# A change to a kernel

A Trainium2 kernel in raw Bass for eight cores. Each change is traced through the code before it is run; then its result is given, and at the end why.

## The inputs

From the reference program:

~~~python
D_MODEL = 1024
BATCH = 1
SEQ = 512
DEPTH = 2
GRID_W = 64
CTX_LEN = 256
N_MIXERS = 4
MIX_CONV = 0
MIX_POOL = 1
MIX_MLA = 2
MIX_CHUNK = 3
BRANCH = D_MODEL
EPS = 1e-6
CONV_WIDTH = 31
POOL_WINDOWS = (2, 4, 8, 16)
POOL_GROUP = BRANCH // len(POOL_WINDOWS)
MLA_HEADS = D_MODEL // 128
MLA_NOPE = 128
MLA_ROPE = 64
MLA_V = 128
MLA_Q_RANK = 3 * D_MODEL // 8
MLA_KV_RANK = D_MODEL // 4
MLA_KVC = MLA_KV_RANK + MLA_ROPE
MLA_SCALE = (MLA_NOPE + MLA_ROPE) ** -0.5
ROPE_THETA = 10000.0
Q_BLOCK = 128
CHUNK = 128
CHUNK_GROUPS = 8
CHUNK_GC = BRANCH // CHUNK_GROUPS
DEPTH_2 = 1
SB_HEADS = 16
SB_HEAD_DIM = 64
SB_WIDTH = SB_HEADS * SB_HEAD_DIM
RET_HEADS = 4
RET_QK_DIM = 256
RET_V_DIM = 2 * RET_QK_DIM
RET_QK_WIDTH = RET_HEADS * RET_QK_DIM
RET_V_WIDTH = RET_HEADS * RET_V_DIM
N_BRANCH = 2
BLOCK = 128
D_FF = -(-8 * D_MODEL // (3 * 256)) * 256
ROPE_BASE = 10000.0
N_MOD = 6
IN_WIDTH = 3 * SB_WIDTH + 2 * RET_QK_WIDTH + 2 * RET_V_WIDTH + N_BRANCH * D_MODEL
def setup_inputs(seed=0):
    out = dict(first_inputs(seed))
    for name, value in second_inputs(seed + 1).items():
        if name != "x":
            out[name + "_2"] = value
    return out
def setup_inputs(seed=0):
    import zlib
    import numpy as np
    out = dict(_drawn_inputs(seed))
    spreads = {}
    factors = {'norm_g': 3.2,
     'b_mod': 5.792,
     'cv_db': 8.0,
     'cv_ln_g': 7.122,
     'cv_ln_b': 8.0,
     'pl_scale': 5.311,
     'g_norm1_2': 13.561,
     'b_branch_2': 62.926,
     'g_norm2_2': 13.07,
     'g_final_2': 8.145}
    for name, (base, spread) in spreads.items():
        noise = np.random.default_rng([zlib.crc32(name.encode()), seed]).standard_normal(out[name].shape)
        drawn = base * np.exp(spread * noise) if base else spread * noise
        out[name] = jnp.asarray(drawn.astype(out[name].dtype))
    for name, factor in factors.items():
        out[name] = (out[name] * factor).astype(out[name].dtype)
    return out
~~~

## The kernel

This version passes the check below. Parts that the changes do not touch are left out, as marked.

~~~python
from contextlib import ExitStack
import numpy as np
import concourse.bass as bass
from concourse import mybir
P = 128
N_CORES = 8
D = 1024
T = 512
OWN = T // N_CORES
KB = D // P
TB = T // P
TILE_W = 256
# ... lines 13 to 25 left out
GROUPS = 4
# ... lines 27 to 35 left out
N_SB = N_POOL_OUT + 4
WIDE = ("sk", "sv", "rk")
STEPS = ("own_h", "late", "late_sum", "late_turn", "pick_h", "split", "scores", "after", "attend", "gain2", "rope", "gates", "ret_scores", "turn_h", "mix_h", "drain", "head_squares",
         "head_norm", "norm2", "final")
def plan():
    items = [("pick_h",), ("sk", 0), ("own_h",), ("sv", 0), ("late_sum", 3), ("sq", 0), ("late_turn", 8), ("split", 2), ("sq", 1), ("br", 0), ("scores", 0), ("late", 2)]
    fill = [("br", 1), ("br", 2), ("br", 3), ("rg", 0), ("rg", 1), ("rg", 2)]
    for g in range(GROUPS - 1):
        items += [("split", 2 * g + 3), ("late", 2), ("sk", g + 1), ("late", 2), ("after", g), fill[2 * g], ("attend", g)]
        items += [("split", 2 * g + 4), ("late", 2), ("sv", g + 1), fill[2 * g + 1], ("late_sum", 4 + g), ("scores", g + 1), ("late_turn", 9 + g)]
        items += [("late", 2)] if g < 2 else []
    items += [("rope",), ("gain2",), ("split", 9), ("rk", 0), ("after", 3), ("rq", 0), ("attend", 3), ("gates", "br")]
    items += [("split", 10), ("rk", 1), ("psb", 0), ("rq", 1), ("rg", 3), ("ret_scores", 0), ("split", 11), ("rk", 2), ("psb", 1)]
    items += [("rk", 3), ("ret_scores", 1), ("ret_scores", 2), ("turn_h", 0), ("ret_scores", 3)] + [("turn_h", q) for q in range(1, 4)]
# ... lines 50 to 57 left out
PLAN = plan()
TILES = [(item, part) for item in PLAN if item[0] not in STEPS for part in range(1 if item[0] in WIDE else 2)]
N_TILES = N_SB + len(TILES)
TILE_NO = {item: N_SB + i for i, (item, part) in enumerate(TILES) if part == 0}
WIDE_NO = {item: w for w, item in enumerate(i for i in PLAN if i[0] in WIDE)}
WIDE_TILE = [TILE_NO[item] for item in WIDE_NO]
PARTS = {"pret": 2, "ffo": 3}
def unit_of(item):
    return item[:2] if item[0] in PARTS else item
def is_first(item):
    return item[0] not in PARTS or item[2] == 0
def is_last(item):
    return item[0] not in PARTS or item[2] == PARTS[item[0]] - 1
UNIT_NO = {}
for _item in PLAN:
    if _item[0] not in WIDE and _item[0] not in STEPS and is_last(_item):
        UNIT_NO[unit_of(_item)] = len(UNIT_NO)
N_BANKS = 4
UNIT_BANK, UNIT_BEFORE, _in_bank = {}, {}, {}
for _item in PLAN:
    _u = unit_of(_item)
    if _item[0] not in WIDE and _item[0] not in STEPS and is_first(_item):
        _order = sorted(range(N_BANKS if UNIT_NO[_u] >= UNIT_NO[("rv", 0)] else 2), key=lambda i: _in_bank.get(i, -1))
        if _item[0] == "sq":
            _order = [2 + _item[1]]
        UNIT_BANK[_u], UNIT_BEFORE[_u] = _order[0], _in_bank.get(_order[0])
        _in_bank[_order[0]] = UNIT_NO[_u]
OWN_KB = KB // 2
def own_blocks(item, part):
    kb = FFB - 2 * KB if item[0] == "ffo" and is_last(item) else KB
    return min(OWN_KB, kb - OWN_KB * part)
def tile_floats(n):
    if n < N_SB or TILES[n - N_SB][0][0] in WIDE:
        return KB * TILE_W
    return own_blocks(*TILES[n - N_SB]) * 2 * TILE_W
RAW_SLOTS = 17
# ... lines 94 to 104 stand in the diff
def chunk_tile(chunk):
    return 2 + (chunk - N_FIRST) // 4
def raw_slot(n):
    return RAW_SLOT[n]
DMA_LOW = tuple(range(N_CONV + 3, N_CONV + 12))
RAW_USE, RAW_BEFORE = [], []
_uses = {}
for _n in range(N_TILES):
    _slot = raw_slot(_n)
    RAW_BEFORE.append(_uses[_slot][-1] if _slot in _uses else None)
    _uses.setdefault(_slot, []).append(_n)
    RAW_USE.append(len(_uses[_slot]))
MOD_G = 512
N_MOD_GROUPS = 12 * D // MOD_G
MOD_CHUNKS = 4
N_CHUNKS = MOD_CHUNKS * N_MOD_GROUPS
FIRST_GROUPS = 4
N_FIRST = MOD_CHUNKS * FIRST_GROUPS
FIRST_RING = 8
CHUNK_RING = 3
EARLY_RING = 5
MOD_SETS = ((0, 1), (1, 1), (2, 1), (3, 1), (4, 2), (6, 4), (10, 2), (12, 4), (16, 2), (18, 2), (20, 2), (22, 2))
MAX_SET = 4
M_CONV_GATE, M_POOL_NORM, M_POOL_GATE, M_MIX_NORM = (i + 1 for i in range(4, 8))
LATE_GROUP = 10
N_EARLY = MOD_CHUNKS * LATE_GROUP
N_LATE = N_CHUNKS - N_EARLY
def reads_of(g):
    return MOD_CHUNKS * g if g <= LATE_GROUP else N_EARLY + (g - LATE_GROUP) // 2
def set_of(g):
    return max(i for i, (first, _) in enumerate(MOD_SETS) if first <= g)
PAD_C = 31
PAD_W = 2 * PAD_C + 1
COLS = {}
_at = 0
for _name, _n in (("norm_g", 16), ("b_mod", 48), ("b_ada", 48), ("cv_db", 8), ("cv_ln_g", 8),
# ... lines 141 to 143 left out
    _at += _n
# ... lines 145 to 152 left out
def build_program(nc, w_stream, mod_stream, x_in, cols_in, const_in, rope_in, own_in, decay_in, out):
    with ExitStack() as ctx:
# ... lines 155 to 160 left out
        def sem(name):
            return ctx.enter_context(nc.semaphore(name))
        K = 1024
# ... lines 164 to 234 left out
        sbk = blocks(place("sbk", v1, 2 * T, F32), T)
# ... lines 236 to 244 left out
        rk = [blocks(place(f"rk_{i}", v1 + 4 * K * i, 2 * T, F32), T) for i in range(2)]
# ... lines 246 to 259 left out
        ps = ctx.enter_context(nc.psum_tensor("ps", [P, 2, 2, T], F32))
        at_ps = ctx.enter_context(nc.psum_tensor("at_ps", [P, 4, T], F32))
        ps_tok = ps[:, :, :, :].rearrange("p s m (h c) -> p s (m h) c", c=TILE_W)
        own_ps = [ps[:, s, m, 0:TILE_W] for s in (1, 0) for m in range(2)]
# ... lines 264 to 268 left out
        hk_banks = [[at_ps[:, r, :] for r in range(2)] if q == 2 else [ps[:, 0, r, :] for r in range(2)] for q in range(4)]
# ... lines 270 to 307 left out
        kv_first, kv_second, sbq_done = sem("kv_first_half"), sem("kv_second_half"), sem("sbq_done")
        z_done, stick_step, stick_ln = sem("z_done"), sem("stick_step"), sem("stick_ln")
        sp_split, after_done, a_exp = sem("sp_split"), sem("after_done"), sem("a_exp")
# ... lines 311 to 359 left out
        GRP_OUT = [ps[:, 0, m, :] for m in range(2)] + [at_ps[:, i, :] for i in range(4)] + [ps[:, 1, m, :] for m in range(2)]
        HALF = (slice(0, TILE_W), slice(TILE_W, T))
        def last_out(n, h):
            return [ps[:, out_bank(n), m, 0:TILE_W] if h == 0 else at_ps[:, 1 + m, 0:TILE_W] for m in range(2)]
        def last_stat(n, h):
            return at_ps[:, 0, 0:TILE_W] if h == 0 else ps[:, out_bank(n), 0, TILE_W:T]
        def raw_free(engine, n):
            if n < N_SB:
                split_done(engine, n)
            elif n in WIDE_TILE:
                split_done(engine, N_SB + WIDE_TILE.index(n))
            else:
                engine.wait_ge(tile_done, n + 1)
        slot_opens = {2: (h_lo_ready, 8 * 4), 3: (h_lo_ready, 8 * 5), 4: (h_lo_ready, 8 * 5), 5: (x_picked, N_CORES), 6: (x_picked, N_CORES)}
        slot_opens |= {i: (tile_done, TILE_NO[("rk", 2 + i % 2)] + 1) for i in range(7, 11)}
        slot_opens |= {i: (hk_turned, KB) for i in range(11, 15)}
        slot_opens |= {15: (s_decayed, RET_HEADS), 16: (mix_done, KB // 2)}
        block = ctx.enter_context(nc.Block())
        @block.sync
        def _(sp):
            sp.dma_start(cols[:, :], cols_in).then_inc(cols_in_s, 16)
            sp.dma_start(x_sb[:, 0:2, :], x_in[:, 0:2, :]).then_inc(x_in_s[0], 16)
            sp.dma_start(c_stage[:, :], const_in).then_inc(const_in_s, 16)
            for i in range(1, 4):
                sp.dma_start(x_sb[:, 2 * i:2 * i + 2, :], x_in[:, 2 * i:2 * i + 2, :]).then_inc(x_in_s[i], 16)
            def first_half(n):
                sp.dma_start(raw_at[n][:, 0:1024], w_stream[n, :, 0:1024]).then_inc(first_w_in[n], 16)
            def second_half(n):
                sp.dma_start(raw_at[n][:, 1024:2048], w_stream[n, :, 1024:2048]).then_inc(w_landed[n], 16)
            first_half(0)
            for c in range(N_FIRST):
                if c == 2 * MOD_CHUNKS:
                    first_half(1)
                if c == 3 * MOD_CHUNKS:
                    second_half(0)
                    second_half(1)
                if c >= FIRST_RING:
                    sp.wait_ge(mod_read, c - FIRST_RING + 1)
                sp.dma_start(first_slot(c), mod_stream[c // MOD_CHUNKS, c % MOD_CHUNKS]).then_inc(first_in[c % FIRST_RING], 16)
# ... lines 399 to 405 stand in the diff
                sp.dma_start(raw_at[slot][:, 0:floats], w_stream[n, :, 0:floats]).then_inc(w_landed[slot], 16)
            def load_chunk(c):
                slot = (c - N_FIRST) % EARLY_RING
                if c >= N_FIRST + EARLY_RING:
                    sp.wait_ge(mod_read, c - EARLY_RING + 1)
                else:
                    sp.wait_ge(mods_ready, FIRST_GROUPS)
                sp.dma_start(early_chunk[slot], mod_stream[c // MOD_CHUNKS, c % MOD_CHUNKS]).then_inc(chunk_in[slot], 16)
            load(2)
            load(3)
            for c in range(N_FIRST, N_FIRST + EARLY_RING):
                load_chunk(c)
            for n in range(4, N_TILES):
                load(n)
                for c in range(N_FIRST, N_EARLY - EARLY_RING):
                    if chunk_tile(c) == n - 2:
                        load_chunk(c + EARLY_RING)
        @block.gpsimd
        def _(pool):
            nc.gpsimd.memset(csil[:, :, :], 0.0).then_inc(csil_zeroed, 1)
            nc.gpsimd.memset(one_col[:, :], 0.0).then_inc(one_col_done, 1)
            pool.wait_ge(one_col_done, 1)
            nc.gpsimd.memset(one_col[:, PAD_C:PAD_C + 1], 1.0).then_inc(one_col_done, 1)
            for i, n in enumerate(DMA_LOW):
                pool.wait_ge(w_negated, i + 1)
                pool.dma_start(w_lo[:, n % 2].bitcast(F32), w_raw[:, n % 2], accum_op=ALU.add).then_inc(lo_added[n % 2], 16)
            for c in range(N_EARLY, N_CHUNKS):
                slot = (c - N_FIRST) % CHUNK_RING
                if c >= N_EARLY + CHUNK_RING:
                    pool.wait_ge(late_step, c - CHUNK_RING - N_EARLY + 1)
                else:
                    pool.wait_ge(mod_read, N_EARLY)
                pool.dma_start(mod_chunk[:, slot], mod_stream[c // MOD_CHUNKS, c % MOD_CHUNKS]).then_inc(late_in[slot], 16)
        @block.tensor
        def _(pe):
            def three(out_ap, a_hi, a_lo, b_hi, b_lo, start, stop, inc=None):
# ... lines 442 to 444 left out
                if inc is not None:
# ... lines 446 to 449 left out
            def tile(n, slot, src_hi, src_lo, before_block=None, ks=range(KB), first=True, last=True, finish=True,
# ... lines 451 to 454 left out
                if before_block is None:
# ... lines 456 to 458 left out
                for i, (m, k) in enumerate(steps):
                    if before_block is not None and m == 0:
                        before_block(k)
                    if quarter is not None and i and i % every == 0:
# ... lines 463 to 465 left out
                    three(ps[:, bank, m, :], w_hi[:, slot, k, c], w_lo[:, slot, k, c], src_hi[:, k, :], src_lo[:, k, :],
                          first and k == ks[0], last and k == ks[-1], inc)
                if quarter is not None:
                    quarter(True)
            def tile_lows_last(n, quarter, src_hi=h_hi, src_lo=h_lo):
                bank, slot = out_bank(n), n % 2
                high_done(pe, n)
                steps = [(m, k) for m in range(2) for k in range(KB)]
                for i, (m, k) in enumerate(steps):
# ... lines 475 to 477 left out
                    for part in (src_hi, src_lo):
                        nc.tensor.matmul(ps[:, bank, m, :], w_hi[:, slot, k, c], part[:, k, :], start=k == 0 and part is src_hi, stop=False,
                                         skip_group_check=True)
                split_done(pe, n)
                for i, (m, k) in enumerate(steps):
# ... lines 483 to 485 left out
                    last = nc.tensor.matmul(ps[:, bank, m, :], w_lo[:, slot, k, c], src_hi[:, k, :], start=False, stop=k == KB - 1,
# ... lines 487 to 514 left out
            def tile_by_halves(u, n, slot, between, m_done, amid=None):
                for h in range(2):
                    if h and amid is not None:
                        amid()
                    for k in range(KB):
                        pe.wait_ge(*((h_lo_ready, 8 * FILL[u] + k + 1) if h else (lo_half, 8 * (u - 2) + k + 1)))
                        for m in range(2):
                            c = slice(P * m, P * m + P)
                            three(ps[:, 0, m, HALF[h]], w_hi[:, slot, k, c], w_lo[:, slot, k, c], h_hi[:, k, HALF[h]], h_lo[:, k, HALF[h]],
# ... lines 524 to 533 left out
            def mod_step(c):
# ... lines 535 to 540 left out
                else:
                    slot, use = (c - N_FIRST) % EARLY_RING, (c - N_FIRST) // EARLY_RING
                    chunk = early_chunk[slot]
                    pe.wait_ge(chunk_in[slot], 16 * use + 16)
# ... lines 545 to 585 left out
            def late_quarters(n, quarter=None):
                count = [0]
                def step(last=False):
                    if quarter is not None:
# ... lines 590 to 623 left out
            def first_block(n, k):
# ... lines 625 to 630 left out
                for m in range(2):
                    c = slice(P * m, P * m + P)
                    three(ps[:, n, m, :], w_hi[:, n, k, c], w_lo[:, n, k, c], h_hi[:, k, :], h_lo[:, k, :], k == 0, k == KB - 1,
# ... lines 634 to 650 left out
            def conv_taps(j):
                pe.wait_ge(y_ready, 2 * j + 2)
                pe.wait_ge(diag_ready, 2 * j + 2)
                if j:
                    pe.wait_ge(conv_step, CONV_BEFORE[j])
                for m in range(2):
                    for i in range(PE_TAPS[j]):
                        t = CONV_W - PE_TAPS[j] + i
                        last = nc.tensor.matmul(at_ps[:, 1 + m, :], diag[:, diag_at[j % 2] + PE_TAPS[j] * m + i, :],
                                                ypad[:, m, t:t + T], start=(i == 0), stop=(i == PE_TAPS[j] - 1),
                                                skip_group_check=True)
                    last.then_inc(pe_taps_done, 1)
                    if m == 0 and mod_at[1] < set_of(LATE_GROUP) and mod_at[0] == MOD_CHUNKS * sum(MOD_SETS[mod_at[1]]):
                        mod_turn(mod_at[1])
                        mod_at[1] += 1
            def conv_sums(ks):
                for k in ks:
                    pe.wait_ge(conv_step, CONV_BEFORE[k // 2 + 1] - 1 + k % 2)
                    nc.tensor.matmul(at_ps[:, 0, :], mean_m[:, :], y_sb[:, k, :], start=(k == 0), stop=(k == KB - 1),
                                     skip_group_check=True).then_inc(conv_summed, 1)
            def third_ready(k):
                if k == 0:
                    pe.wait_ge(a_copied, 1)
                    pe.wait_ge(first_w_hi, 3)
                    pe.wait_ge(first_w_lo, 3)
                elif k == 4:
                    split_ready(2)
            for j in range(1, 4):
                for n in (N_CONV + 2 * j, N_CONV + 2 * j + 1):
                    if n in DMA_LOW:
                        tile_lows_last(n, mod_quarter)
                    else:
                        tile(n, n % 2, h_hi, h_lo, third_ready, quarter=mod_quarter)
                conv_taps(j - 1)
            tile_lows_last(N_CONV + 8, mod_quarter)
            conv_taps(3)
# ... lines 687 to 697 stand in the diff
            tile(N_CONV + 11, 1, h_hi, h_lo, quarter=square_all, every=2)
            update_tiles(N_CONV_OUT, 1, 2, src_hi=g_hi, src_lo=g_lo, ready=h_block(1))
            split_ready(N_POOL)
            tile_by_halves(2, N_POOL, 0, lambda: late_sum(0), (None, tile_done))
            for i in range(1, 8):
                tile_lows_last(N_POOL + i, late_quarters(N_POOL + i))
            assert mod_at == [N_EARLY, set_of(LATE_GROUP)]
            split_ready(N_GRP)
            for g in range(4):
                pe.wait_ge(g_lo_ready, 2 * g + 2)
                if g in (0, 3):
                    pe.wait_ge(gs_ready, 7 if g == 0 else 8)
                elif g == 1:
                    mod_turn(7)
                elif g == 2:
                    pe.wait_ge(mods_ready, 8)
                for m in range(2):
                    out_ap = GRP_OUT[2 * g + m]
                    for k in range(2):
                        c = slice(P * m, P * m + P)
                        three(out_ap, w_hi[:, 0, 2 * g + k, c], w_lo[:, 0, 2 * g + k, c], g_hi[:, 2 * g + k, :],
                              g_lo[:, 2 * g + k, :], k == 0, k == 1,
                              (tile_done if g == 3 and m == 1 else grp_done) if k == 1 else None)
            update_tiles(N_POOL_OUT, 3, 3, ready=h_block(3))
            def turn(u):
                pe.wait_ge(y_copied, u + 1)
                if u:
                    pe.wait_ge(y_taken, u)
                pe.wait_ge(mods_ready, turned[0])
                turned[1] = u + 1
                for c in range(2):
                    last = nc.tensor.transpose(turn_flat[:, P * c:P * c + P], y_copy[:, u % 2, P * c:P * c + P],
                                               eye_r[:, :].bitcast(F32))
                last.then_inc(y_turned, 1)
            def own_item(item, src, src0, ready):
                bank, before = UNIT_BANK[unit_of(item)], UNIT_BEFORE[unit_of(item)]
                if item[0] == "sq" and item[1] == 0:
                    pe.wait_ge(kv_first, 1)
                    pe.wait_ge(kv_second, 1)
                elif item == ("br", 0):
                    pe.wait_ge(kv_first, 2)
                    pe.wait_ge(kv_second, 2)
                if is_first(item) and before is not None:
                    pe.wait_ge(y_copied, before + 1)
                for part in range(2):
                    n = TILE_NO[item] + part
                    pe.wait_ge(w_landed[raw_slot(n)], 16 * RAW_USE[n])
                    blocks_here = own_blocks(item, part)
                    for kk in range(blocks_here):
                        k = OWN_KB * part + kk
                        if ready is not None:
# ... lines 749 to 759 left out
            def first_value_highs():
                high_done(pe, N_SB + 1)
                pe.wait_ge(root_ready, 4)
                for tb in range(2):
                    c = slice(P * tb, P * tb + P)
                    for k in range(KB):
                        for part in (h_hi, h_lo):
                            nc.tensor.matmul(ps_tok[:, 1, tb, :], part[:, k, c], w_hi[:, 0, k, :],
                                             start=tb == 0 and k == 0 and part is h_hi, stop=False, skip_group_check=True)
# ... lines 769 to 781 left out
            def wide_tile(item, between):
                kind, i, w = item[0], item[1], WIDE_NO[item]
                split_ready(N_SB + w)
                if kind == "rk" and i:
                    pe.wait_ge(rot_read, i)
                elif w > 1:
                    pe.wait_ge(kv_first, w)
                    pe.wait_ge(kv_second, w)
# ... lines 790 to 793 left out
                if item == ("sv", 0):
                    first_value_rest(between)
                    return
                if item == ("sk", 1):
                    pe.wait_ge(y_copied, UNIT_NO[("sq", 1)] + 1)
                for m, k in [(m, k) for m in range(2) for k in range(KB)]:
                    inc = (tile_done if m else block_done) if k == KB - 1 else None
                    if kind == "sv":
                        continue
                    c = slice(P * m, P * m + P)
                    three(ps[:, 0, m, :], hi[:, k, c], lo[:, k, c], h_hi[:, k, :], h_lo[:, k, :], k == 0, k == KB - 1, inc)
                    if m == 0 and k == KB - 1:
                        between()
                if kind == "sv":
# ... lines 808 to 815 left out
            def scores(g):
                pe.wait_ge(kv_first, 2 * g + 1)
                pe.wait_ge(kv_second, 2 * g + 1)
# ... lines 819 to 821 left out
                for j in range(TB):
                    c = slice(P * j, P * j + P)
                    for p in range(2):
                        nc.tensor.matmul(z_ps[:, j, P * p:P * p + P], sbk[:, p, c], sbq[:, 2 * g + p, :],
# ... lines 826 to 829 left out
            def subtract_after(g):
# ... lines 831 to 836 left out
                last.then_inc(after_done, 1)
            def attend(g):
                pe.wait_ge(a_exp, g + 1)
                pe.wait_ge(kv_first, 2 * g + 2)
                pe.wait_ge(kv_second, 2 * g + 2)
# ... lines 842 to 849 left out
            def ret_scores(h):
                pe.wait_ge(rk_done, 2 * h + 2)
                pe.wait_ge(rq_done, 2 * (h // 2) + 2)
                if h == 0:
                    pe.wait_ge(a_exp, GROUPS)
                elif h >= 2:
                    pe.wait_ge(s_decayed, h - 1)
                for j in range(TB):
                    for c in range(2):
                        k = slice(P * j, P * j + P)
                        last = nc.tensor.matmul(at_ps[:, h % 2, OWN * j:OWN * j + OWN], rk[h % 2][:, c, k], rq[:, h, c, :],
                                                start=j == 0 and c == 0, stop=j == TB - 1 and c == 1, skip_group_check=True)
                last.then_inc(s_done, 1)
            def turn_h(q):
# ... lines 864 to 871 left out
                for r in range(2):
                    bank = hk_banks[q][r]
                    for i in range(4):
                        tb, c = 2 * r + i // 2, i % 2
                        for part in (h_hi, h_lo):
                            last = nc.tensor.matmul(bank[:, P * i:P * i + P], part[:, 2 * q + c, P * tb:P * tb + P], eye_r[:, :],
                                                    start=i == 0 and part is h_hi, stop=i == 3 and part is h_lo, skip_group_check=True)
                    last.then_inc(hk_turned, 1)
            def mix_h(q):
                pe.wait_ge(hk_first, q + 1)
                pe.wait_ge(hk_second, q + 1)
                if q == 0:
                    pe.wait_ge(s_decayed, RET_HEADS)
                    pe.wait_ge(o_copied, 2 * GROUPS)
# ... lines 886 to 915 left out
            def own_source(kind, item):
                if kind in ("sq", "br", "rq", "rg"):
                    return h_own, 0, (h_own_ready, 1)
                if kind == "psb":
                    return osb, 0, (o_copied, 2 * GROUPS)
# ... lines 921 to 930 left out
            def flush():
                if pending is not None:
                    turn(pending)
            for item in PLAN:
# ... lines 935 to 938 left out
                elif kind not in STEPS:
                    src, src0, ready = own_source(kind, item)
                    if ready is not None:
# ... lines 942 to 970 left out
        def _(act):
            def split(n, slot):
                act.wait_ge(w_landed[slot], (n - slot) * 8 + 16)
                if n in DMA_LOW:
                    nc.scalar.activation(w_lo[:, slot], w_raw[:, slot], ACT.Copy, scale=-1.0).then_inc(w_negated, 1)
                nc.scalar.activation(w_hi[:, slot], w_raw[:, slot], ACT.Copy).then_inc(w_hi_done, 1)
            def done(n):
                act.wait_ge(tile_done, n + 1)
            def squares(u, k, src, dst=None, inc=sq_ready):
# ... lines 980 to 985 left out
                nc.scalar.activation(sq[:, k % SQ_RING, :] if dst is None else dst, src, ACT.Square).then_inc(inc, 1)
# ... lines 987 to 994 left out
            def norm_hi(u, n_free, ks=range(KB)):
                r, part = SHIFT[u]
                idx = NORM_NO[u]
                if n_free:
                    done(n_free - 1)
# ... lines 1000 to 1004 left out
            def update_steps(n0, u):
                for j in range(3):
                    done(n0 + j)
# ... lines 1008 to 1013 left out
            def norm_by_halves(n, u):
# ... lines 1015 to 1041 left out
                done(n)
# ... lines 1043 to 1045 left out
            def copy_set(i):
# ... lines 1047 to 1049 left out
                nc.scalar.activation(mod_copy[:, :], at_ps[:, 3, 0:TILE_W], ACT.Copy).then_inc(mod_copied, 1)
            def take_set(i):
                first, n = MOD_SETS[i]
                act.wait_ge(mod_summed, i + 1)
                nc.scalar.activation(set_cols(mods, first, n), set_ps(n), ACT.Copy).then_inc(mods_ready, 1)
# ... lines 1055 to 1064 left out
            def first_hi(n):
                act.wait_ge(first_w_in[n], 16)
                nc.scalar.activation(w_hi[:, n, 0:4], w_raw[:, n, 0:4], ACT.Copy).then_inc(first_w_hi, 1)
            def second_hi(n):
                act.wait_ge(w_landed[n], 16)
                nc.scalar.activation(w_hi[:, n, 4:8], w_raw[:, n, 4:8], ACT.Copy).then_inc(w_hi_done, 1)
# ... lines 1071 to 1084 left out
            for j in range(4):
                n = N_CONV + 2 * j
                done(n)
                if j:
                    act.wait_ge(y_ready, 2 * j)
                else:
                    act.wait_ge(w_landed[0], 32)
                    nc.scalar.activation(w_hi[:, 0, 0:4], w_raw[:, 0, 0:4], ACT.Copy).then_inc(first_w_hi, 1)
                    act.wait_ge(h_lo_ready, 8)
                nc.scalar.activation(sa[:, 0:2, :], ps[:, n % 2], ACT.Copy).then_inc(a_copied, 1)
                if j:
                    split(n + 2, n % 2)
                else:
                    nc.scalar.activation(w_hi[:, 0, 4:8], w_raw[:, 0, 4:8], ACT.Copy).then_inc(w_hi_done, 1)
                done(n + 1)
                nc.scalar.activation(sa[:, 2:4, :], ps[:, (n + 1) % 2], ACT.Sigmoid).then_inc(sig_ready, 1)
# ... lines 1101 to 1108 left out
                for m in range(2):
                    for i in range(PE_TAPS[j]):
                        c = COLS["dw"] + CONV_W * (2 * j + m) + CONV_W - PE_TAPS[j] + i
                        last = nc.scalar.activation(diag[:, diag_at[j % 2] + PE_TAPS[j] * m + i, :],
                                                    eye_r[:, :].bitcast(F32), ACT.Copy, scale=cols[:, c:c + 1])
# ... lines 1114 to 1118 left out
            def gate(j):
                n = N_CONV + 8 + j
                done(n)
                nc.scalar.activation(gs_sb[:, 2 * j:2 * j + 2, :], ps[:, n % 2], ACT.Silu).then_inc(gs_ready, 1)
# ... lines 1123 to 1134 left out
            for k in range(KB):
# ... lines 1136 to 1138 left out
                nc.scalar.activation(g_hi[:, k, :], y_sb[:, k, :], ACT.Copy).then_inc(h_hi_ready, 1)
# ... lines 1140 to 1143 left out
            for j in range(4):
                n = N_POOL + j
                done(n)
                if j:
                    act.wait_ge(g_lo_ready, 2 * j)
                nc.scalar.activation(vpad[:, :, POOL_PAD:POOL_PAD + T], ps[:, n % 2], ACT.Copy).then_inc(v_copied, 1)
                split(n + 2, n % 2)
                for m in range(2):
                    act.wait_ge(pooled, 2 * j + m + 1)
                    nc.scalar.activation(g_hi[:, 2 * j + m, :], pool_b[:, m, 0:T], ACT.Copy).then_inc(g_hi_ready, 1)
                if j == 0:
                    copy_set(6)
                elif j == 2:
                    take_set(6)
            for j in range(4):
                n = N_POOL + 4 + j
                done(n)
                if j == 3:
                    copy_set(7)
                nc.scalar.activation(gs_sb[:, 2 * j:2 * j + 2, :], ps[:, n % 2], ACT.Silu).then_inc(gs_ready, 1)
                split(n + 2, n % 2)
                if j == 3:
                    take_set(7)
            for k in range(KB):
                act.wait_ge(grp_y, k + 1)
                nc.scalar.activation(h_hi[:, k, :], sa[:, k % 4, :], ACT.Copy).then_inc(h_hi_ready, 1)
            done(N_GRP)
            split(N_GRP + 2, N_GRP % 2)
            update_steps(N_POOL_OUT, 3)
            def wide_split(w):
                n = WIDE_TILE[w]
                done(WIDE_TILE[w - 2])
                act.wait_ge(w_landed[raw_slot(n)], 16 * RAW_USE[n])
                nc.scalar.activation(w_hi[:, (w + 1) % 2], raw_wide[raw_slot(n)], ACT.Copy).then_inc(w_hi_done, 1)
            def wide_first(item):
                kind, i, w = item[0], item[1], WIDE_NO[item]
                if kind == "rk":
                    return
                act.wait_ge(block_done, w + 1)
                if i:
# ... lines 1184 to 1189 stand in the diff
                u = UNIT_NO[unit_of(item)]
                if u >= 2:
                    act.wait_ge(y_turned, u - 1)
                nc.scalar.activation(y_copy[:, u % 2, :], own_ps[UNIT_BANK[unit_of(item)]], ACT.Copy).then_inc(y_copied, 1)
            def own_rest(item):
                kind, i, u = item[0], item[1], UNIT_NO[unit_of(item)]
                if kind == "ff":
                    act.wait_ge(y_turned, u + 1)
                    if i:
                        act.wait_ge(y_taken, u)
                    nc.scalar.activation(f_silu[:, :, :], turn_ps.rearrange("p (c s) t -> p c s t", s=2)[:, :, 0, :],
                                         ACT.Silu).then_inc(f_silu_done, 1)
                elif kind in ("out", "ffo"):
                    act.wait_ge(x_new, (0 if kind == "out" else 2) + i + 1)
                    nc.scalar.activation(t_own[:, 4 * i:4 * i + 4, :], x_own[:, 4 * i:4 * i + 4, :], ACT.Square).then_inc(xo_sq, 1)
                    if kind == "ffo" and i == 0:
                        log_table()
            def softplus_log(g):
                act.wait_ge(z_done, g + 1)
                if g:
                    act.wait_ge(o_done, g)
                nc.scalar.activation(z_tmp[:, :], z_flat, ACT.Abs).then_inc(stick_step, 1)
                act.wait_ge(stick_step, 2 * g + 1)
                nc.scalar.activation(z_tmp[:, :], z_tmp[:, :], ACT.Exp, scale=-1.0).then_inc(stick_step, 1)
                act.wait_ge(stick_step, 2 * g + 2)
                nc.scalar.activation(z_tmp[:, :], z_tmp[:, :], ACT.Ln, bias=1.0).then_inc(stick_ln, 1)
            def attended(g):
                act.wait_ge(o_done, g + 1)
                for half in range(2):
                    r = slice(64 * half, 64 * half + 64)
                    nc.scalar.activation(osb[r, 2 * g:2 * g + 2, :], o_ps[r, :, r], ACT.Copy).then_inc(o_copied, 1)
            def inverse_own(src, dst, scale, stat, count, root, rs_sem):
                act.wait_ge(stat, count)
                nc.scalar.activation(dst, src, ACT.Ln, scale=scale, bias=eps_c[:, 0:1]).then_inc(root, 1)
                act.wait_ge(root, count)
                nc.scalar.activation(dst, dst, ACT.Exp, scale=-0.5).then_inc(rs_sem, 1)
            pending = later = None
            for item in PLAN:
                kind = item[0]
                if kind in WIDE:
                    if pending is not None:
                        own_rest(pending)
                    wide_first(item)
                    pending = None
                    if later is not None:
                        attended(later)
                        later = None
                elif kind not in STEPS:
                    done(TILE_NO[item] + 1)
                    if is_last(item):
                        copy_out(item)
                    if pending is not None:
                        own_rest(pending)
                    pending = item if is_last(item) else None
                    if later is not None:
                        attended(later)
# ... lines 1246 to 1251 stand in the diff
                    elif kind == "late_turn":
                        take_set(item[1])
                    elif kind == "scores":
                        softplus_log(item[1])
                    elif kind == "after":
                        act.wait_ge(after_done, item[1] + 1)
                        nc.scalar.activation(z_tmp[:, :], z_flat, ACT.Exp).then_inc(a_exp, 1)
                    elif kind == "attend":
                        later = item[1]
                    elif kind == "rope":
                        act.wait_ge(mods_ready, len(MOD_SETS))
                        act.dma_start(rope, rope_in).then_inc(rope_in_s, 16)
                        act.dma_start(decay, decay_in).then_inc(decay_in_s, 16)
                    elif kind == "turn_h":
                        q = item[1]
                        act.wait_ge(hk_turned, 2 * q + 1)
                        nc.scalar.activation(hk[q][:, 0:2, :].rearrange("p j d -> p (j d)"), hk_banks[q][0],
                                             ACT.Copy).then_inc(hk_first, 1)
                    elif kind == "mix_h":
                        q = item[1]
                        act.wait_ge(mix_done, q + 1)
                        nc.scalar.activation(mix[:, 2 * q:2 * q + 2, :, :], mix_bank(q).rearrange("p (k h t) -> p k h t", k=2, t=OWN),
                                             ACT.Copy).then_inc(mix_copied, 1)
                    elif kind == "gates" and item[1] == "br":
                        act.wait_ge(y_taken, UNIT_NO[("br", 3)] + 1)
                        nc.scalar.activation(gates[:, :, :], gates[:, :, :], ACT.Sigmoid).then_inc(gates_done, 1)
                    elif kind == "gates":
                        act.wait_ge(y_taken, UNIT_NO[("rg", 3)] + 1)
                        nc.scalar.activation(rg[:, :, :], rg[:, :, :], ACT.Silu).then_inc(gates_done, 1)
                        log_table()
                    elif kind == "head_squares":
                        h = item[1]
                        act.wait_ge(y_taken, UNIT_NO[("rv", h)] + 1)
                        if h:
                            act.wait_ge(head_stat, h)
                        nc.scalar.activation(head_sq[:, :, :], o_raw[:, 4 * h:4 * h + 4, :], ACT.Square).then_inc(head_sq_done, 1)
# ... lines 1288 to 1301 left out
                    elif kind == "drain" and pending is not None:
# ... lines 1303 to 1305 left out
        def _(dve):
            def split(n, slot):
                assert n not in DMA_LOW
                dve.wait_ge(w_hi_done, n + 1)
                nc.vector.tensor_tensor(w_lo[:, slot], w_raw[:, slot], w_hi[:, slot].bitcast(F32), ALU.subtract).then_inc(w_lo_done, 1)
            def done(n):
                dve.wait_ge(tile_done, n + 1)
            def low(dst, src, hi, inc, scale=None):
                if scale is None:
# ... lines 1315 to 1343 left out
            def add_squares(u, j):
                before = 5 * (u - 2)
                for k in (2 * j, 2 * j + 1):
                    dve.wait_ge(sq_ready, 8 * u + k + 1)
                    if k == 0:
                        continue
# ... lines 1350 to 1372 left out
            def update_steps(n0, u, gate, x0, late_ops):
                r, part = GATE[gate]
                dve.wait_ge(mods_ready, {"conv": M_CONV_GATE, "pool": M_POOL_GATE}[gate])
                for j in range(3):
# ... lines 1377 to 1379 left out
                    for m in range(2):
                        done(n)
                        k = 2 * j + m
                        c = mod_col(r, part, k)
                        nc.vector.scalar_tensor_tensor(x_sb[:, k, :], ps[:, out_bank(n), m, :], mods[:, c:c + 1], x_sb[:, k, :],
# ... lines 1385 to 1480 left out
            for j in range(4):
# ... lines 1482 to 1486 left out
                done(n + 1)
# ... lines 1488 to 1503 left out
            done(N_CONV_OUT - 2)
# ... lines 1505 to 1533 left out
            for j in range(4):
                n = N_POOL + j
                win = 2 << j
                done(n)
# ... lines 1538 to 1547 left out
                assert src is pool_a
# ... lines 1549 to 1570 left out
            for j in range(4):
                n = N_POOL + 4 + j
                done(n)
# ... lines 1574 to 1577 left out
            def group_y(k):
                if k == 7:
                    done(N_GRP)
# ... lines 1581 to 1591 left out
            done(N_GRP - 1)
# ... lines 1593 to 1610 left out
                    src, sel = x_sb[:, :, OWN * c:OWN * c + OWN], own_const[:, O_SEL + c:O_SEL + c + 1]
                    if c == 0:
                        nc.vector.tensor_scalar(x_own[:, :, :], src, sel, None, ALU.mult).then_inc(x_picked, 1)
                    else:
                        dve.wait_ge(x_picked, c)
                        nc.vector.scalar_tensor_tensor(x_own[:, :, :], src, sel, x_own[:, :, :], ALU.mult, ALU.add).then_inc(x_picked, 1)
            def own_h():
                for c in range(N_CORES):
                    src, sel = rs[:, OWN * c:OWN * c + OWN], own_const[:, O_SEL + c:O_SEL + c + 1]
                    if c == 0:
                        nc.vector.tensor_scalar(rs_own[:, :], src, sel, None, ALU.mult).then_inc(rs_picked, 1)
                    else:
                        dve.wait_ge(rs_picked, c)
                        nc.vector.scalar_tensor_tensor(rs_own[:, :], src, sel, rs_own[:, :], ALU.mult, ALU.add).then_inc(rs_picked, 1)
                dve.wait_ge(x_picked, N_CORES)
                mark(nc.vector.tensor_tensor(x_gain[:, :, :], x_own[:, :, :], along(gp[:, :], OWN), ALU.mult))
                dve.wait_ge(rs_picked, N_CORES)
                settle()
                mark(nc.vector.tensor_tensor(t_own[:, :, :], x_gain[:, :, :], over(rs_own[:, :], KB), ALU.mult))
                settle()
                c = mod_col(SHIFT[3][0], SHIFT[3][1], 0)
                nc.vector.tensor_tensor(h_own[:, :, :], t_own[:, :, :], along(mods[:, c:c + KB], OWN), ALU.add).then_inc(h_own_ready, 1)
            update_steps(N_POOL_OUT, 3, "pool", 8, (3, 3, 0))
            dve.wait_ge(x_updated, 2 * KB)
            def wide_split(w):
                slot = raw_slot(WIDE_TILE[w])
                dve.wait_ge(w_hi_done, N_SB + w + 1)
                nc.vector.tensor_tensor(w_lo[:, (w + 1) % 2], raw_wide[slot], w_hi[:, (w + 1) % 2].bitcast(F32),
                                        ALU.subtract).then_inc(w_lo_done, 1)
            def own_shift(shift_col):
                halves = [slice(KB // 2 * i, KB // 2 * i + KB // 2) for i in range(2)]
                for i, ks in enumerate(halves):
                    mark(nc.vector.tensor_tensor(t_own[:, ks, :], x_gain[:, ks, :], over(rs_own[:, :], KB // 2), ALU.mult))
                settle()
                for i, ks in enumerate(halves):
# ... lines 1646 to 1651 stand in the diff
                        dve.wait_ge(rope_in_s, 16)
                    a, b, cos, sin = ps[:, 0, 0, :], ps[:, 0, 1, :], rope[:, 0, :], rope[:, 1, :]
                    mark(nc.vector.tensor_tensor(rt[:, 0, :], a, cos, ALU.mult))
                    mark(nc.vector.tensor_tensor(rt[:, 2, :], b, sin, ALU.mult))
                    mark(nc.vector.tensor_tensor(rt[:, 1, :], a, sin, ALU.mult))
                    nc.vector.tensor_tensor(rt[:, 3, :], b, cos, ALU.mult).then_inc(rot_read, 1)
                    settle()
                    dve.wait_ge(*((z_done, GROUPS), (o_done, GROUPS), (s_done, 1), (s_done, 2))[i])
                    nc.vector.tensor_tensor(rk[i % 2][:, 0, :], rt[:, 0, :], rt[:, 2, :], ALU.subtract).then_inc(rk_done, 1)
                    dve.wait_ge(rot_read, i + 1)
                    nc.vector.tensor_tensor(rk[i % 2][:, 1, :], rt[:, 1, :], rt[:, 3, :], ALU.add).then_inc(rk_done, 1)
                    dve.wait_ge(rk_done, 2 * i + 2)
                    return
                if i:
                    dve.wait_ge(z_done if kind == "sk" else o_done, i)
                if kind == "sk":
                    nc.vector.tensor_copy(sbk[:, 1, :], ps[:, 0, 1, :]).then_inc(kv_second, 1)
                else:
                    nc.vector.tensor_copy(sbv[:, 2:4, :], ps_tok[:, 0 if i else 1, 2:4, :]).then_inc(kv_second, 1)
            def update_own(u, i, gate):
                c = mod_col(gate[0], gate[1], 4 * i)
                bs = slice(4 * i, 4 * i + 4)
                nc.vector.tensor_tensor(y_sum[:, u % 2], turn_ps, along(mods[:, c:c + 4], OWN), ALU.mult).then_inc(y_taken, 1)
                dve.wait_ge(y_taken, u + 1)
                nc.vector.tensor_tensor(x_own[:, bs, :], x_own[:, bs, :], y_sum[:, u % 2], ALU.add).then_inc(x_new, 1)
                dve.wait_ge(x_new, (0 if gate == GATE_OUT else 2) + i + 1)
                g = COLS["g_final"] + 4 * i
                gain_col = gp2[:, bs] if gate == GATE_OUT else cols[:, g:g + 4]
                mark(nc.vector.tensor_tensor(x_gain[:, bs, :], x_own[:, bs, :], along(gain_col, OWN), ALU.mult))
            def take(item):
                kind, i, u = item[0], item[1], UNIT_NO[unit_of(item)]
                turned = turn_ps
                bs = slice(4 * i, 4 * i + 4)
                dve.wait_ge(y_turned, u + 1)
                if kind == "br":
# ... lines 1687 to 1705 left out
                elif kind == "psb":
# ... lines 1707 to 1734 left out
            for item in PLAN:
                kind = item[0]
                if kind in WIDE:
                    if pending is not None:
# ... lines 1739 to 1741 left out
                elif kind not in STEPS:
                    if pending is not None:
                        take(pending)
                    pending = item if is_last(item) else None
                else:
# ... lines 1747 to 1783 left out
                    elif kind == "drain" and pending is not None:
# ... lines 1785 to 1793 left out
def _shape_constants():
# ... lines 1795 to 1815 left out
    for c in range(N_CORES):
# ... lines 1817 to 1821 left out
        own.append(np.ascontiguousarray(np.concatenate([sel, mask, (f(RK_SCALE) * rope[:, :, mine]).reshape(P, -1)], axis=1)))
        d = np.where(diff >= 0, np.exp(np.maximum(diff, 0)[None] * log_gamma[:, None, None]), 0).astype(f)
        decay.append(np.ascontiguousarray(d.reshape(RET_HEADS, TB, P, OWN).transpose(2, 0, 1, 3)))
    return const, rope, own, decay
def kernel(**inputs):
# ... lines 1827 to 1841 left out
    by_kind = {kind: w_in[:, p:q] for kind, p, q in zip(("sq", "sk", "sv", "rq", "rk", "rv", "rg", "br"), cuts[:-1], cuts[1:])}
    by_kind |= {"psb": a["w_proj_sb_2"][0], "out": a["w_out_2"][0], "pret": a["w_proj_ret_2"][0], "ffo": a["w_ffn_out_2"][0]}
    wide_tiles = {kind: _weight_tiles(by_kind[kind]) for kind in WIDE}
    for item, part in TILES:
        kind, j = item[:2]
        if kind in WIDE:
            tiles.append(wide_tiles[kind][j].reshape(P, -1))
            continue
# ... lines 1850 to 1859 left out
        tiles.append(tile.reshape(P, -1))
# ... lines 1861 to 1887 left out
~~~

## The check

Each version is built for the chip and then run in the instruction-level simulator with its race detector on. The run must end, and the outputs must be finite and agree with the reference within bounds. A version can fail by a data race, a semaphore race, a deadlock, NaN or inf, wrong values, a read of memory that it has not written, or a refusal by the build. The simulator fills memory that was never written with NaN and refuses most reads of bytes that still belong to an earlier tile.

## Change 1, to the kernel above

~~~diff
--- before.py
+++ after.py
@@ -94,11 +94,16 @@
 FIRST_SLOTS = (2, 1, 3, 4, 0, 5, 6)
 def after_tile(item):
     return TILE_NO[item] + (0 if item[0] in WIDE else 1)
-SLOT_OPENS = {after_tile(("rk", 2)) + 8: (8, 10), after_tile(("rk", 3)) + 10: (7, 9), after_tile(("rk", 3)) + 12: (15, 11, 12, 13, 14),
-              after_tile(("rk", 3)) + 17: (16,)}
+SLOT_OPENS = {after_tile(("rk", 2)) + 9: (8, 10), after_tile(("rk", 3)) + 11: (7, 9), after_tile(("rk", 3)) + 13: (15, 11, 12, 13, 14),
+              after_tile(("rk", 3)) + 18: (16,)}
+LENT_TILE = TILE_NO[("psb", 1)]
+LENT_SLOT = 16
 RAW_SLOT = [n % 2 for n in range(N_SB + 2)]
 _order = list(FIRST_SLOTS)
 for _n in range(N_SB + 2, N_TILES):
+    if _n == LENT_TILE:
+        RAW_SLOT.append(LENT_SLOT)
+        continue
     _order = list(SLOT_OPENS.get(_n, ())) + _order
     RAW_SLOT.append(_order[0])
     _order = _order[1:] + _order[:1]
@@ -399,7 +404,11 @@
             sp.dma_start(own_const[:, :], own_in).then_inc(own_in_s, 16)
             def load(n):
                 slot, floats = raw_slot(n), tile_floats(n)
-                if RAW_BEFORE[n] is not None:
+                if n == LENT_TILE:
+                    sp.wait_ge(after_done, GROUPS)
+                elif RAW_BEFORE[n] == LENT_TILE:
+                    sp.wait_ge(*slot_opens[slot])
+                elif RAW_BEFORE[n] is not None:
                     raw_free(sp, RAW_BEFORE[n])
                 else:
                     sp.wait_ge(*slot_opens[slot])
@@ -687,11 +696,13 @@
             tile_lows_last(N_CONV + 9, mod_quarter)
             conv_sums(range(6))
             tile_lows_last(N_CONV + 10, mod_quarter)
-            conv_sums(range(6, KB))
             assert mod_at == [N_EARLY, set_of(LATE_GROUP)]
-            squared = []
+            summed, squared = [], []
             def square_all(last=False):
-                if not squared:
+                if not summed:
+                    conv_sums(range(6, KB))
+                    summed.append(True)
+                elif not squared:
                     for k in range(KB):
                         norm_stat(1, k)
                     squared.append(True)
@@ -1184,6 +1195,9 @@
                     act.wait_ge(z_done if kind == "sk" else o_done, i)
                 if kind == "sk":
                     nc.scalar.activation(sbk[:, 0, :], ps[:, 0, 0, :], ACT.Copy).then_inc(kv_first, 1)
+                    if i == 0:
+                        done(WIDE_TILE[w])
+                        nc.scalar.activation(sbk[:, 1, :], ps[:, 0, 1, :], ACT.Copy).then_inc(kv_second, 1)
                 else:
                     nc.scalar.activation(sbv[:, 0:2, :], ps_tok[:, 0 if i else 1, 0:2, :], ACT.Copy).then_inc(kv_first, 1)
             def copy_out(item):
@@ -1246,6 +1260,9 @@
                         later = None
                 else:
                     if kind == "split":
+                        if item[1] == 10 and later is not None:
+                            attended(later)
+                            later = None
                         wide_split(item[1])
                     elif kind == "late_sum":
                         copy_set(set_of(LATE_GROUP + 2 * item[1]))
@@ -1646,6 +1663,8 @@
                     nc.vector.tensor_tensor(h_own[:, ks, :], t_own[:, ks, :], along(shift_col[:, ks], OWN), ALU.add).then_inc(h_ffn_ready, 1)
             def wide_second(item):
                 kind, i, w = item[0], item[1], WIDE_NO[item]
+                if item == ("sk", 0):
+                    return
                 done(WIDE_TILE[w])
                 if kind == "rk":
                     if i == 0:
~~~

### Trace

1. The hunks in order.
 - Slot tables: `SLOT_OPENS` keys each move up by one. `LENT_TILE` (first tile of `("psb", 1)`) takes raw slot 16 and leaves the rotation.
 - SP `load`: the lent tile waits on `after_done`. The next user of slot 16 waits on `slot_opens[16]`.
 - PE: `conv_sums(range(6, KB))` moves into the first quarter call of tile `N_CONV + 11`. It touches `at_ps[:, 0]`, `conv_step`, `conv_summed`.
 - ACT `wide_first`: for `("sk", 0)` it also copies `ps[:, 0, 1]` to `sbk[:, 1]` and increments `kv_second`.
 - ACT plan loop: `attended(3)` runs at `("split", 10)`. It touches `o_ps`, `osb`, `o_copied`.
 - DVE `wide_second`: returns at once for `("sk", 0)`.

2. Slot keys. Let R be the tile of `("rk", 2)`. The plan then gives `psb 1` tiles R+1 and R+2, and `rk 3` tile R+3. The lent tile is R+1. The old keys were R+8, R+13, R+15, R+20; the new ones are R+9, R+14, R+16, R+21. None equals R+1, so `continue` skips no opening. With one tile outside the rotation, each opening falls one tile later. At R+9 slot 8 is taken and SP waits `tile_done` R+1, which PE reaches with tiles up to R only. At R+14 slot 7 waits for R+4, already loaded. Later openings relative to the tile stream cannot create a new cycle.

3. Lent tile size and counts. `own_blocks` gives 4, so `tile_floats` is 4*2*256 = 2048 floats, the same as a wide tile. The lent load raises `w_landed[16]` to 16 with `RAW_USE` 1. The second user at R+21 has `RAW_USE` 2 and its wait becomes 32. The PE wait uses `16 * RAW_USE[n]`, so counts agree. Before the second load, `RAW_BEFORE[n] == LENT_TILE` selects `(mix_done, 4)`. `mix_h` follows `psb 1` in the PE stream, and the Trainium skill states that matmuls complete in program order, so the lent bytes have been read by then. Third and later users go through `raw_free`.

4. Could the lent load overwrite live data, or hang? SP waits `after_done` at 4. `subtract_after(3)` needs tiles up to `rk 0`, all loaded earlier in SP's order, so there is no cycle. Which buffers share slot 16 is in the omitted placement lines. `after_done` marks the end of PE reads of the stick-breaking operands, but the occupant cannot be named. The point stays open.

5. `conv_sums`. In tile `N_CONV + 11`, `every=2` gives calls at i = 2, 4, ..., 14 and one final call. The first call now issues sums 6 and 7, the second the eight `norm_stat(1, k)`. Sums 0..5 were issued before with `start` at k=0, and k=7 carries `stop`. The tile itself writes a `ps` bank, not `at_ps[:, 0]`, so the open group is not cleared by it. Does the tile's own start need `conv_summed` 8? Its weights need `tile_done` of tile 9 and the DMA low part. The old code already had `norm_stat` inside this tile, so consumers of the sums could run while the tile was open. The ACT lines between the gates are omitted, but nothing printed closes a cycle.

6. `attended(3)`. After `("attend", 3)`, `later` is 3. `gates br` leaves it, and `split 10` now consumes it. It waits `o_done` 4. PE's `attend(3)` needs `a_exp` 4, incremented by ACT at `after 3`, and `kv` counts of 8 from earlier work. PE needs nothing from `wide_split(10)` before it. `o_copied` still totals 8, as `later` is cleared. This closes, and gives `psb 0` its source earlier.

7. Second half of `sk 0` on ACT. The first copy waits `block_done`, the second waits `done(WIDE_TILE[0])`, and both read PSUM into SBUF, legal for ScalarE. The banks `ps[:, 0, 0]` and `ps[:, 0, 1]` are complete when read. DVE skips its copy, so the total of `kv_second` is unchanged: one per wide key or value tile.

8. Is the order of the `kv_second` increments kept? Formerly increments 1 (`sk 0`) and 2 (`sv 0`) both came from DVE, in its order. Now increment "1" comes from ACT and that of `sv 0` from DVE: `nc.vector.tensor_copy(sbv[:, 2:4, :], ...).then_inc(kv_second, 1)`. DVE reaches it after `own_h`, needing `done(WIDE_TILE[1])` only, because `if i:` is false. So the question is whether PE's tile `sv 0` can finish before ACT's copy.

9. PE in `wide_tile(("sv", 0))`: w is 1, and `elif w > 1` is false, so neither `kv_first` nor `kv_second` is waited on. Its output is `ps_tok[:, 1]`, a different bank pair from `sk 0`, so no bank reuse forces a wait. `first_value_highs` waits for the weight highs and `root_ready` 4. ACT's plan loop has no split between `sk 0` and `sv 0`; the first plan split is 2. ACT's next work, `wide_first(("sv", 0))`, only follows PE's `block_done` and PE does not need its result to finish the tile. The body of `first_value_rest` is partly omitted; the printed lines hold no wait on ACT's second copy. DVE's `own_h` waits on `x_picked`, `rs_picked` and its own marks, none from that ACT copy.

10. Who waits? Before `sq 0`, PE does `pe.wait_ge(kv_first, 1)` and `pe.wait_ge(kv_second, 1)`. `kv_first` 1 is raised by ACT's first copy, which precedes the second. `kv_second` 1 can be raised by ACT (`sk 0`) or by DVE (`sv 0`): PE has finished `sv 0` before `sq 0`, so DVE may have incremented while ACT's second copy is still pending. The wait no longer names one increment. Typical timing has ACT first, since `sv 0` takes many matmuls, but no printed semaphore enforces it.

11. Consequence. `sq 0` writes `own_ps[2]`, which is `ps[:, 0, 0]`; `sq 1` writes `own_ps[3]`, which is `ps[:, 0, 1]`, the bank ACT's second copy reads. The intervening `late_turn` may order `sq 1` through an ACT copy, in omitted lines. `scores(0)` comes after `br 0`, which waits `kv_second` 2, so `sbk[:, 1]` itself is settled. The ambiguous wait at `sq 0` remains whatever happens to the data. Later counts (`w` > 1) need both increments and are sound.

12. Weighing. The lent slot's unseen neighbour is possible but unshown; slot counts, conv sums and `attended` close. The exposed fault is `kv_second`: two engines increment it unordered, and a wait for 1 can be met by either. With the race detector on, the forecast is a semaphore race there. It could be spared only by an unseen wait inside `first_value_rest`.

Verdict before the run: it fails with a semaphore race (chance of passing: 24 in 100).

### Result

The version failed with a semaphore race.

~~~text
SemaphoreRace: PE (I-2902) waits for semaphore $209 kv_second_half >= 1, which can be met by Activation (I-5457) (incremented it to 1) and also by DVE (I-6904) (incremented it to 2): on hardware the wait may pass after either.
~~~

## Trying a fix

Step 10 found this: `sq 0` waits `kv_second_half` >= 1, Activation's copy for `sk 0` makes it 1, and DVE's `sv 0` copy makes it 2 without waiting for Activation. The repair must order DVE's increment after Activation's; a DVE wait before that copy keeps the moved copy.

~~~diff
--- before.py
+++ after.py
@@ -1684,4 +1684,6 @@
                 if i:
                     dve.wait_ge(z_done if kind == "sk" else o_done, i)
+                else:
+                    dve.wait_ge(kv_second, 1)
                 if kind == "sk":
                     nc.vector.tensor_copy(sbk[:, 1, :], ps[:, 0, 1, :]).then_inc(kv_second, 1)
~~~

Only `sv 0` reaches the new `else`, so DVE raises `kv_second` to 2 after Activation's 1, and an increment ordered after the counted one is safe for the waits for 1. Activation's copy needs only tile `sk 0`, so no cycle arises and totals stay. The remaining risk is later in the run: the tile lent to slot 16, whose neighbours in memory are not printed. Chance of passing: 79 in 100.

The patched version passed the check.

The run confirms that the reported race is gone and that the version with the lent slot passes the check; the patched version was not run on a chip. The patch cures the fault: in its own order, DVE raises `kv_second` for `("sv", 0)` only once the copy for `("sk", 0)` has been counted. It keeps every hunk and gives up only DVE's freedom to pass ACT there. The try's "must" is too strong: an order that puts DVE's increment after PE's wait for 1 would also have removed the race. No run tested a hunk alone.

## Why change 1 failed

A wait for a count is safe against a further increment that is ordered after the wait, or after the increments that the wait counted. Before the change, DVE's program order gave the second: it made both increments itself, first for `("sk", 0)`, then for `("sv", 0)`.

Harm to a chip is unclear. `sq 0` writes `ps[:, 0, 0]`, guarded by `kv_first`, and `scores(0)` follows the wait for 2 at `("br", 0)`. `sq 1` writes `ps[:, 0, 1]`, which ACT reads. Whether `late_turn` orders that write behind the copy stands in left-out lines. If nothing does, the bank collision that the Trainium skill's PSUM page describes could occur.

The trace in hindsight. Steps 8 to 10 decided it. Two claims are wrong or too broad. Step 4 says that `after_done` marks the end of PE's reads of the stick-breaking operands. That is too broad: ACT writes `z_tmp` once more after `after_done`, and `attend(3)` then waits for `a_exp` 4 and for `kv_first` and `kv_second` 8 before its own matmuls. Step 12 says that the fault could be spared "only by an unseen wait inside `first_value_rest`"; a wait on DVE before its `sv 0` copy also spares it, which is where the repair puts one. The slot keys R+9, R+14, R+16 and R+21, the 2048 floats, the wait of 32 and the `own_ps` indices recount correctly. Steps 4, 5, 9 and 11 rested partly on left-out lines. The failing run settles step 9's doubt: nothing there ordered the increments. The lent slot of step 4 stands in the patched version too, and the check found no fault in it.

To carry over. When one of several increments of a counting semaphore moves to another engine, check for each wait below the full total that every increment it does not count is ordered after the wait or after the increments that it counts.
